# A change to a kernel

A Trainium2 kernel in raw Bass. Each change is traced through the code before it is run; then its result is given, and at the end why.

## The inputs

From the reference program:

~~~python
D_MODEL = 1024
BATCH = 1
SEQ = 256
DEPTH = 2
CHUNK = 64
Q_BLOCK = 128
HEAD_DIM = 64
D_MIX = D_MODEL
RET_HEADS = 6
RET_DIM = HEAD_DIM
DSA_HEADS = 5
DSA_DIM = HEAD_DIM
IDX_HEADS = 4
IDX_DIM = 64
DSA_TOPK_MAX = 256
DIFF_HEADS = 5
DIFF_QK_DIM = HEAD_DIM // 2
DIFF_V_DIM = 2 * DIFF_QK_DIM
D_RET = RET_HEADS * RET_DIM
D_DSA = DSA_HEADS * DSA_DIM
D_DIFF = DIFF_HEADS * DIFF_V_DIM
D_FF = 2816
N_BUCKETS = 32
MAX_DISTANCE = 128
N_BIAS_HEADS = DSA_HEADS + DIFF_HEADS
ROPE_BASE = 10000.0
LN_EPS = 1e-5
HEAD_NORM_EPS = 1e-6
DEEPNORM_ALPHA = (2 * DEPTH) ** 0.25
DEEPNORM_BETA = (8 * DEPTH) ** -0.25
IN_SPLITS = (D_RET, D_RET, D_RET, D_RET,
             D_DSA, D_DSA, D_DSA,
             IDX_HEADS * IDX_DIM, IDX_DIM, IDX_HEADS,
             2 * DIFF_HEADS * DIFF_QK_DIM, 2 * DIFF_HEADS * DIFF_QK_DIM, D_DIFF)
V_SEGMENTS = (2, 6, 12)
N_IN = sum(IN_SPLITS)
kernel_name = "hymba_style_retention_dsa_diffattn_macaron_deepnorm"
def setup_inputs(seed: int = 0) -> dict:
    key = jax.random.key(seed)
    ks = jax.random.split(key, 14)
    f32 = jnp.float32
    nrm = lambda k, shape: jax.random.normal(k, shape, f32)
    col_scale = jnp.concatenate([
        jnp.full((n,), DEEPNORM_BETA if i in V_SEGMENTS else 1.0, f32) for i, n in enumerate(IN_SPLITS)])
    return {
        "x": nrm(ks[0], (BATCH, SEQ, D_MODEL)),
        "w_in": nrm(ks[1], (DEPTH, D_MODEL, N_IN)) * (D_MODEL ** -0.5) * col_scale,
        "w_out": nrm(ks[2], (DEPTH, D_MIX, D_MODEL)) * (D_MIX ** -0.5) * DEEPNORM_BETA,
        "ffn1_wg": nrm(ks[3], (DEPTH, D_MODEL, D_FF)) * (D_MODEL ** -0.5),
        "ffn1_wu": nrm(ks[4], (DEPTH, D_MODEL, D_FF)) * (D_MODEL ** -0.5) * DEEPNORM_BETA,
        "ffn1_wd": nrm(ks[5], (DEPTH, D_FF, D_MODEL)) * (D_FF ** -0.5) * DEEPNORM_BETA,
        "ffn2_wg": nrm(ks[6], (DEPTH, D_MODEL, D_FF)) * (D_MODEL ** -0.5),
        "ffn2_wu": nrm(ks[7], (DEPTH, D_MODEL, D_FF)) * (D_MODEL ** -0.5) * DEEPNORM_BETA,
        "ffn2_wd": nrm(ks[8], (DEPTH, D_FF, D_MODEL)) * (D_FF ** -0.5) * DEEPNORM_BETA,
        "ln_g": 1.0 + 0.02 * nrm(ks[9], (DEPTH, 3, D_MODEL)),
        "ln_b": 0.02 * nrm(ks[10], (DEPTH, 3, D_MODEL)),
        "diff_lambda": 0.1 * nrm(ks[11], (DEPTH, 4, DIFF_QK_DIM)),
        "diff_subln_g": 1.0 + 0.02 * nrm(ks[12], (DEPTH, DIFF_V_DIM)),
        "rel_bias": 0.2 * nrm(ks[13], (N_BUCKETS, N_BIAS_HEADS)),
    }
def setup_inputs(seed=0):
    import zlib
    import numpy as np
    out = dict(_drawn_inputs(seed))
    spreads = {}
    factors = {'diff_subln_g': 8.0}
    for name, (base, spread) in spreads.items():
        noise = np.random.default_rng([zlib.crc32(name.encode()), seed]).standard_normal(out[name].shape)
        drawn = base * np.exp(spread * noise) if base else spread * noise
        out[name] = __import__('jax').numpy.asarray(drawn.astype(out[name].dtype))
    for name, factor in factors.items():
        out[name] = (out[name] * factor).astype(out[name].dtype)
    return out
~~~

## The kernel

This version passes the check below. Parts that the changes do not touch are left out, as marked.

~~~python
from contextlib import ExitStack
import concourse.bass as bass
from concourse import mybir
F32 = mybir.dt.float32
F32R = mybir.dt.float32r
ALU = mybir.AluOpType
ACT = mybir.ActivationFunctionType
AX_X = mybir.AxisListType.X
P = 128
SEQ = 256
TT = SEQ // P
D = 1024
KT = D // P
DFF = 2816
FT = DFF // P
DEPTH = 2
HD = 64
RET_HEADS, DSA_HEADS, IDX_HEADS, DIFF_HEADS = 6, 5, 4, 5
D_RET, D_DSA, D_DIFF = RET_HEADS * HD, DSA_HEADS * HD, DIFF_HEADS * HD
TOPK = SEQ // 4
N_BUCKETS = 32
N_BIAS = DSA_HEADS + DIFF_HEADS
LN_EPS = 1e-5
HEAD_NORM_EPS = 1e-6
ALPHA = (2 * DEPTH) ** 0.25
UC = 256
MAPW = 3 * P
# ... lines 28 to 32 left out
RG = 3 * D_RET
AQ = 4 * D_RET
# ... lines 35 to 40 left out
UNITS = [
    ("iq", IQ, 256, 0), ("ik", IK, 128, 0),
    ("aqk", AQ, 256, 0), ("aqk", AQ + 256, 256, 2), ("aqk", AQ + 512, 128, 4),
# ... lines 44 to 52 stand in the diff
DVE_KINDS = ("rg", "rqk")
DVE_UNITS = [u for u in range(NU) if UNITS[u][0] in DVE_KINDS]
ACT_UNITS = [u for u in range(NU) if UNITS[u][0] not in DVE_KINDS]
JOBS = {
    2: [("S", 0), ("S", 1)], 3: [("S", 2), ("S", 3)],
    8: [("S", 4), ("S", 5)], 9: [("S", 6), ("S", 7)],
    10: [("T", 0), ("T", 1), ("S", 8), ("S", 9)],
    11: [("V", 0), ("V", 1), ("T", 2), ("T", 3), ("S", 10), ("S", 11)],
    12: [("V", 2), ("V", 3), ("T", 4), ("S", 12)],
# ... lines 62 to 72 stand in the diff
DSA0, DIFF0, RET0 = IDX_HEADS, IDX_HEADS + DSA_HEADS, IDX_HEADS + DSA_HEADS + 2 * DIFF_HEADS
WO_TILES = [4, 5, 6, 7, 3, 2, 1, 0]
# ... lines 75 to 77 left out
FFN_GU = [0, FT + NU]
MIX_GU = FT
GU_LAYER = 2 * FT + NU
# ... lines 81 to 86 left out
def mixer_kernel(nc, x, w_in, w_out, ffn1_wg, ffn1_wu, ffn1_wd, ffn2_wg, ffn2_wu, ffn2_wd, ln_g, ln_b,
# ... lines 88 to 91 left out
    with ExitStack() as ctx:
        def sb(name, shape, dt=F32):
            return ctx.enter_context(nc.sbuf_tensor(name, shape, dt))
        def sem(name):
            return ctx.enter_context(nc.semaphore(name))
        xT_hi = sb("xT_hi", [P, KT, SEQ], F32R)
        xT_lo = sb("xT_lo", [P, KT, SEQ], F32R)
        resid = sb("resid", [P, TT, D])
        normed = sb("normed", [P, TT, D])
# ... lines 101 to 108 left out
        gainT = sb("gainT", [P, DEPTH * 3 * KT])
        shiftT = sb("shiftT", [P, DEPTH * 3 * KT])
        ident = sb("ident", [P, P])
        work = sb("work", [P, 8, MAPW])
        work_flat = work[:, :, :].rearrange("p a b -> p (a b)")
# ... lines 114 to 117 left out
        x32 = work_flat[:, 4 * MAPW:4 * MAPW + 4 * SEQ].rearrange("p (a b) -> p a b", a=4)
        stats = sb("stats", [P, TT, 2, 6])
# ... lines 120 to 135 left out
        rg = sb("rg", [P, TT, D_RET])
        nbias = sb("nbias", [P, N_BIAS, SEQ])
        decay = sb("decay", [P, RET_HEADS, SEQ])
        rot = sb("rot", [P, 2, SEQ])
        maps = work[:, 0:4, :]
        score = work[:, 4:6, :]
        mapsT = work[:, 6:8, :]
# ... lines 143 to 149 left out
        head_sum = sb("head_sum", [P, TT, RET_HEADS])
        head_var = sb("head_var", [P, TT, RET_HEADS])
        head_rstd = sb("head_rstd", [P, TT, RET_HEADS])
        lam_dot = sb("lam_dot", [P, DEPTH * 2])
        lam_exp = sb("lam_exp", [P, DEPTH, 2])
        lam_const = sb("lam_const", [P, 2, DEPTH])
        neg_lam = sb("neg_lam", [P, DEPTH])
        subln = sb("subln", [P, DEPTH, HD])
        early = rqkT[:, :, :].rearrange("p a b -> p (a b)")
        ln_rows = early[0:DEPTH * 3 * KT, 0:2 * P].rearrange("p (a b) -> p a b", a=2)
        rel_rows = early[0:N_BUCKETS, 2 * P:2 * P + N_BIAS]
        onehot = early[0:N_BUCKETS, 3 * P:3 * P + MAPW]
        lam_vecs = early[:, 8 * P:10 * P].rearrange("p (l a d) -> p l a d", l=DEPTH, a=4)
        lam_prod = early[:, 10 * P:11 * P].rearrange("p (l a d) -> p l a d", l=DEPTH, a=2)
# ... lines 164 to 175 stand in the diff
        tables_in = sem("tables_in")
        raw_gu_in = [sem(f"raw_gu_in{i}") for i in range(4)]
# ... lines 178 to 184 left out
        gu_used = sem("gu_used")
# ... lines 186 to 188 left out
        taken_act = sem("taken_act")
# ... lines 190 to 194 left out
        var_ready = sem("var_ready")
        rstd_ready = sem("rstd_ready")
# ... lines 197 to 203 stand in the diff
        logits_ready = sem("logits_ready")
        unsel_ready = sem("unsel_ready")
# ... lines 206 to 208 left out
        tanh_ready = sem("tanh_ready")
        swap_ready = sem("swap_ready")
        rot_ready = sem("rot_ready")
        t_mm = sem("t_mm")
        pT_ready = sem("pT_ready")
        retp_ready = sem("retp_ready")
        v_mm = sem("v_mm")
        o_taken = sem("o_taken")
# ... lines 217 to 220 left out
        ln_mm = sem("ln_mm")
        ln_taken = sem("ln_taken")
# ... lines 223 to 228 left out
        class Links:
            def __init__(self, eng, s):
                self.eng, self.s, self.n, self.base = eng, s, 0, 0
            def __call__(self, ins):
# ... lines 233 to 238 stand in the diff
            return l * WD_LAYER + g + 1 + CREDIT
        def gu_landed(l, slot, uses):
# ... lines 241 to 263 left out
        def psum_taken(l, g):
            if g < FT:
                return taken_dve, hidden_count(l, 0, g)
            if g < MIX_GU + NU:
                u = g - MIX_GU
                if u in ACT_UNITS:
                    return taken_act, l * len(ACT_UNITS) + ACT_UNITS.index(u) + 1
                return taken_dve, l * TAKEN_DVE_LAYER + FT + DVE_UNITS.index(u) + 1 + CREDIT
            return taken_dve, hidden_count(l, 1, g - MIX_GU - NU)
        block = ctx.enter_context(nc.Block())
        @block.sync
        def _(sp):
            def load_gu_ffn(l, which, pair0, i):
# ... lines 277 to 280 left out
                for half, w in enumerate((wg[which], wu[which])):
                    sp.dma_start(raw_gu[:, 2 * slot + half, :].rearrange("p (k c) -> p k c", c=UC),
                                 w[l].rearrange("(k p) c -> p k c", p=P)[:, :, bass.ds(col, UC)],
                                 ).then_inc(raw_gu_in[2 * slot + half], 16)
# ... lines 285 to 313 left out
            sp.dma_start(resid[:, :, :], x[0].rearrange("(t p) d -> p t d", p=P)).then_inc(x_in, 16)
# ... lines 315 to 331 left out
            sp.wait_ge(resid_ready, 3 * DEPTH + 1)
            sp.dma_start(out[0].rearrange("(t p) d -> p t d", p=P), resid[:, :, :]).then_inc(out_done, 16)
# ... lines 334 to 336 left out
        def _(pe):
            def three(out_ap, a_hi, a_lo, b_hi, b_lo, start, stop, last=None):
                pe.matmul(out_ap, a_hi, b_hi, start=start, stop=False)
# ... lines 340 to 346 stand in the diff
                        xT_wait(norm, k)
                    a = off + k * cols
                    last = three(ps[:, bank, col0:col0 + SEQ], gu_hi[:, g2, a:a + P], gu_lo[:, g2, a:a + P],
                                 xT_hi[:, k, :], xT_lo[:, k, :], k == 0, k == KT - 1)
                return last
            def project_N(g2, first, width, cols, bank, col0):
                for t in range(TT):
                    for k in range(KT):
                        a = k * cols + first
                        tok = slice(t * P, (t + 1) * P)
                        last = three(ps[:, bank, col0 + t * width:col0 + (t + 1) * width],
# ... lines 358 to 360 left out
            def ffn_up(l, which, f0, i, norm=None):
                g = FFN_GU[which] + f0
                pe.wait_ge(gu_ready, gu_count(l, g) + i * 4)
                s, v = psum_taken(l, g - 2)
                pe.wait_ge(s, v + i * 4)
                b = g % 2
                project_T(b, 0, P, BANK_GU + b, 0, norm)
                project_T(b, KT * P, P, BANK_GU + b, SEQ).then_inc(gu_used, 1)
            def down(l, g, i, first, last_tile, a_hi, a_lo, norm):
                w = g % 2
                for t in range(TT):
# ... lines 372 to 378 stand in the diff
                if not last_tile:
                    last.then_inc(wd_used, 1)
                else:
                    pe.matmul(ps[0:1, BANK_GU, 0:1], ident[0:1, 0:1], ident[0:1, 0:1], start=True,
# ... lines 383 to 389 left out
            def transposes_x(n, src, ready):
                for t in range(TT):
                    ready(t)
                    for k in range(KT):
                        last = pe.transpose(ps[:, BANKS_X[k // 2], (k % 2) * SEQ + t * P:(k % 2) * SEQ + (t + 1) * P],
# ... lines 395 to 405 stand in the diff
                        g = FFN_WD[which] + f0 - 1
# ... lines 407 to 411 left out
            def norm_out(l, j):
                n = 3 * l + j
                transposes_x(n + 1, normed, lambda t: pe.wait_ge(normed_ready, 2 * n + t + 1))
            def map_blocks():
                return [(0, 0, 0), (P, 1, 0), (2 * P, 1, 1)]
            def scores(l, n):
                bank = BANK_S + n % 2
# ... lines 419 to 429 left out
                base = HD * (h % 2)
# ... lines 431 to 442 left out
            def transposes_p(l, n):
# ... lines 444 to 451 left out
                for c, _, _ in map_blocks():
                    last = pe.transpose(ps[:, BANK_T + n % 2, c:c + P], maps[:, slot, c:c + P], ident[:, :])
                last.then_inc(t_mm, 1)
            def product_v(l, n):
                if n < 10:
                    pe.wait_ge(pT_ready, l * 10 + n + 1)
                    v, h = (av, n) if n < DSA_HEADS else (dv, n - DSA_HEADS)
                    if n == DSA_HEADS:
                        pe.wait_ge(o_taken, 3 * l + 1)
                else:
# ... lines 462 to 480 stand in the diff
                    pe.wait_ge(mix_ready, l * KT + n - 1)
                for t in range(TT):
                    c = t * P
                    last = pe.transpose(ps[:, BANK_GU + n % 2, c:c + P], mixed[:, t, k * P:(k + 1) * P],
                                        ident[:, :])
# ... lines 486 to 492 left out
            def mixer(l):
                for u, (kind, _, cols, _) in enumerate(UNITS):
                    g = MIX_GU + u
                    b = g % 2
                    bank = BANK_GU + b
                    pe.wait_ge(gu_ready, gu_count(l, g))
                    pe.wait_ge(*psum_taken(l, g - 2))
# ... lines 500 to 508 left out
                    for job, n in JOBS.get(u, []):
                        if job == "S":
                            if n == 0:
                                pe.wait_ge(taken_act, l * len(ACT_UNITS) + 2)
                            if n == DSA0:
                                pe.wait_ge(taken_act, l * len(ACT_UNITS) + 5)
                            if n == DIFF0:
                                pe.wait_ge(taken_act, l * len(ACT_UNITS) + 10)
                            if n == DIFF0 + 6:
                                pe.wait_ge(taken_act, l * len(ACT_UNITS) + 11)
# ... lines 519 to 523 left out
                        elif job == "T":
# ... lines 525 to 531 left out
                        wo_down(l, n)
            pe.sem_inc(gu_used, CREDIT)
# ... lines 534 to 545 stand in the diff
                mixer(l)
                norm_out(l, 1)
                ffn(l, 1)
                if l < DEPTH - 1:
                    norm_out(l, 2)
        @block.scalar
        def _(act):
            def hi_gu_ffn(l, which, f0, i):
# ... lines 554 to 556 left out
                for half in range(2):
                    act.wait_ge(raw_gu_in[2 * slot + half],
# ... lines 559 to 601 left out
                next_units(1)
            def x_out(n, lj):
# ... lines 604 to 610 stand in the diff
                    else:
                        c = lj * KT + k
                        ins = act.activation(x32[:, k % 4, :], src, ACT.Identity, bias=shiftT[:, c:c + 1],
                                             scale=gainT[:, c:c + 1])
                    ins.then_inc(x32_ready, 1)
            def evict(l, u):
                kind, _, cols, at = UNITS[u]
                g = MIX_GU + u
                bank = BANK_GU + g % 2
                act.wait_ge(gu_used, gu_count(l, g))
                tiles = ps[:, bank, :].rearrange("p (j s) -> p j s", j=2)
# ... lines 622 to 629 left out
                elif kind in ("aqk", "dqk"):
# ... lines 631 to 634 left out
                    else:
                        for hk in range(2 * at, 2 * at + 2 * (cols // P)):
                            src = tiles[HD * (hk % 2):HD * (hk % 2) + HD, hk // 2 - at, :]
                            h = hk % 5
                            dst = (qT if hk < 5 else kT)[HD * (h % 2):HD * (h % 2) + HD, h // 2, :]
                            last = act.mul(dst, src, scale) if hk < 5 else act.copy(dst, src)
                elif kind == "rg":
                    act.activation(rg[:, :, at:at + cols], sides, ACT.Tanh, scale=0.5).then_inc(tanh_ready, 1)
# ... lines 643 to 645 left out
                else:
                    dst = {"av": av, "dv": dv, "rv": rv}[kind]
                    last = act.copy(dst[:, :, at:at + cols], sides)
                last.then_inc(taken_act, 1)
            def job_of(l, job, n):
# ... lines 651 to 663 left out
                elif job == "T":
                    act.wait_ge(t_mm, l * 10 + n + 1)
                    if n >= 2:
                        act.wait_ge(v_mm, l * 16 + n - 1)
                    act.copy(mapsT[:, n % 2, :], ps[:, BANK_T + n % 2, 0:MAPW]).then_inc(pT_ready, 1)
            def mixer(l):
# ... lines 670 to 681 left out
                act.wait_ge(gu_used, gu_count(l, MIX_GU + NU - 1))
                for n in range(KT):
                    k = WO_TILES[n]
                    act.wait_ge(mixT_mm, l * KT + n + 1)
                    act.copy(mixT_hi[:, k, :], ps[:, BANK_GU + n % 2, 0:SEQ]
                             ).then_inc(mix_hi_ready, 1)
                    if n == 1:
# ... lines 689 to 695 stand in the diff
            act.dma_start(ln_rows[:, 1, :], ln_b.rearrange("l j (k p) -> (l j k) p", p=P)).then_inc(params_in, 16)
            act.dma_start(rel_rows, rel_bias).then_inc(params_in, 16)
            act.dma_start(onehot, c_onehot).then_inc(params_in, 16)
# ... lines 699 to 701 left out
            def next_after_ffn(l, which):
                if which == 0:
                    return lambda u: hi_gu_mix(l, u)
                if l < DEPTH - 1:
# ... lines 706 to 720 left out
        def _(dve):
            link = Links(dve, dve_link)
            tt = dve.tensor_tensor
            stt = dve.scalar_tensor_tensor
            def lo(dst, raw, hi):
                return tt(dst, raw, hi.bitcast(F32), ALU.subtract)
            def lo_gu_ffn(l, which, f0, i):
                g = FFN_GU[which] + f0
                pair0, pos = f0 // 2, f0 % 2
                slot, _, _ = ffn_slot(which, pair0)
                dve.wait_ge(gu_hi_ready, gu_count(l, g) - CREDIT + i * 4)
                for half in range(2):
                    c = slice(half * KT * P, (half + 1) * KT * P)
                    last = lo(gu_lo[:, g % 2, c].rearrange("p (k c) -> p k c", c=P),
                              raw_gu[:, 2 * slot + half, :].rearrange("p (k c) -> p k c", c=UC)
                              [:, :, pos * P:(pos + 1) * P],
                              gu_hi[:, g % 2, c].rearrange("p (k c) -> p k c", c=P))
                last.then_inc(gu_ready, 1)
            def lo_gu_mix(l, u):
# ... lines 740 to 743 left out
                lo(gu_lo[:, g % 2, 0:n], raw_gu[:, slot, 0:n], gu_hi[:, g % 2, 0:n]).then_inc(gu_ready, 1)
            def lo_wd_ffn(l, which, f0, i):
# ... lines 746 to 748 left out
                lo(wd_lo[:, g % 2, :], raw_wd[:, slot, f0 % 2, :], wd_hi[:, g % 2, :]).then_inc(wd_ready, 1)
            def lo_wd_mix(l, n):
                g = WO_WD + n
                slot, _ = wo_slot(n // 2)
                pos = WO_TILES[n] - WO_PAIRS[n // 2]
                dve.wait_ge(wd_hi_ready, wd_count(l, g) - CREDIT)
                lo(wd_lo[:, g % 2, :], raw_wd[:, slot, pos, :], wd_hi[:, g % 2, :]).then_inc(wd_ready, 1)
            def hidden(l, which, f0, i):
                g = FFN_GU[which] + f0
                bank = ps[:, BANK_GU + g % 2, :]
# ... lines 759 to 761 left out
                link(stt(hid[:, b, :], th[:, b, :], 1.0, bank[:, 0:SEQ], ALU.add, ALU.mult))
                link(stt(hid[:, b, :], hid[:, b, :], 0.25, bank[:, SEQ:2 * SEQ], ALU.mult, ALU.mult))
                wd_g = FFN_WD[which] + f0
                dve.wait_ge(wd_used, wd_count(l, wd_g - 2) + i * 4)
# ... lines 766 to 771 stand in the diff
                with dve.Fori(0, (FT - 2) // 4) as i:
                    link.base = i * LINKS_FFN_PASS
                    for f0 in range(1, 5):
                        hidden(l, which, f0 - 1, i)
                        lo_gu_ffn(l, which, f0 + 1, i)
                        lo_wd_ffn(l, which, f0, i)
# ... lines 778 to 783 stand in the diff
                hidden(l, which, FT - 1, 0)
                next_units(1)
            def norm_sums(l, j):
                n = 3 * l + j
                dve.wait_ge(resid_ready, n + 1)
                for t in range(TT):
# ... lines 790 to 798 stand in the diff
                        finish_norm(l, j, 0)
                finish_norm(l, j, 1)
            def finish_norm(l, j, t):
                n = 3 * l + j
# ... lines 803 to 818 stand in the diff
                        ).then_inc(taken_dve, 1)
                elif kind == "rqk":
                    dve.wait_ge(gu_used, gu_count(l, g))
                    r = at // 2
                    if l > 0 or r > 0:
                        dve.wait_ge(rot_ready, 3 * l + r)
                    tiles = bank.rearrange("p (j s) -> p j s", j=2)
                    tt(rqkT[:, at:at + 2, :], tiles, rot[:, 0:1, :].broadcast_to([P, 2, SEQ]), ALU.mult)
                    for q in range(4):
                        a, b = 32 * q, 32 * (q ^ 1)
                        last = tt(rot_swap[b:b + 32, :, :], tiles[a:a + 32],
# ... lines 830 to 833 left out
            def job_of(l, job, n):
# ... lines 835 to 847 left out
                elif job == "S" and n < RET0:
# ... lines 849 to 856 left out
                    if free is not None:
                        dve.wait_ge(t_mm, l * 10 + free)
                    for t in range(TT):
                        c = slice(t * P, t * P + (t + 1) * P)
                        last = dve.tensor_tensor_reduce(
                            out=maps[:, n % 4, c], in0=ps[:, BANK_S + n % 2, c], in1=table[t], scale=1.0,
                            scalar=3.4e38, op0=ALU.add, op1=ALU.min, accum_out=nmax[:, e, t:t + 1])
                    last.then_inc(logits_ready, 1)
# ... lines 865 to 876 stand in the diff
                elif job == "V" and n == 9:
                    diff_out(l)
            def combine(l, h):
# ... lines 880 to 882 left out
                link(dve.reciprocal(rsums[:, e0:e0 + 2, :], psums[:, e0:e0 + 2, :]))
                link(tt(comb[:, h, :], psums[:, e0, :], rsums[:, e0 + 1, :], ALU.mult))
                link(dve.tensor_scalar(comb[:, h, :], comb[:, h, :], neg_lam[:, l:l + 1], None, ALU.mult))
                for t in range(TT):
                    c = slice(t * P, t * P + (t + 1) * P)
# ... lines 888 to 894 left out
            def dsa_out(l):
                dve.wait_ge(v_mm, l * 16 + DSA_HEADS)
# ... lines 897 to 902 left out
                dve.sem_inc(o_taken, 1)
                dve.sem_inc(mixed_ready, 1)
            def diff_out(l):
                dve.wait_ge(v_mm, l * 16 + 10)
                r0 = rsums[:, DSA_HEADS:DSA_HEADS + 2 * DIFF_HEADS, :].rearrange("p (h m) t -> p h m t", m=2)
                dst = mixed[:, :, D_RET + D_DSA:D]
# ... lines 909 to 913 left out
                dve.sem_inc(o_taken, 1)
                tmp = head_tmp[:, :, 0:D_DIFF]
                link(tt(tmp, dst, dst, ALU.mult))
                dve.tensor_reduce(head_var[:, :, 0:DIFF_HEADS], heads_of(tmp, DIFF_HEADS), axis=AX_X, op=ALU.add
                                  ).then_inc(var_ready, 1)
                dve.wait_ge(rstd_ready, pow_count(l, 2))
                link(tt(heads_of(dst, DIFF_HEADS), heads_of(dst, DIFF_HEADS),
                        spread(head_rstd[:, :, 0:DIFF_HEADS], HD), ALU.mult))
                link(tt(dst.rearrange("p t (h d) -> p (t h) d", d=HD) if False else heads_of(dst, DIFF_HEADS),
                        heads_of(dst, DIFF_HEADS),
                        subln[:, l, :].unsqueeze(1).unsqueeze(1).broadcast_to([P, TT, DIFF_HEADS, HD]), ALU.mult))
                dve.sem_inc(mixed_ready, 1)
            def ret_centre(l):
# ... lines 927 to 945 stand in the diff
                dve.wait_ge(rstd_ready, pow_count(l, 3))
                link(tt(heads_of(dst, RET_HEADS), heads_of(dst, RET_HEADS), spread(head_rstd[:, :, :], HD), ALU.mult))
                dve.sem_inc(mixed_ready, 1)
            def topk_round(l, r):
                src, dst = score[:, r % 2, :], score[:, (r + 1) % 2, :]
                for t in range(TT):
                    c = slice(t * P, t * P + (t + 1) * P)
                    last = dve.max(best8[:, t, :], src[:, c])
                link(last)
# ... lines 955 to 961 left out
            def mixer(l):
                for u in range(NU + 1):
# ... lines 964 to 972 left out
                    for job, n in JOBS.get(u - 1, []):
                        if job == "V" and n in (DSA_HEADS - 1, 9):
# ... lines 975 to 978 left out
                    if ("V", DSA_HEADS - 1) in JOBS.get(u - 1, []):
                        dsa_out(l)
                    if ("V", 9) in JOBS.get(u - 1, []):
                        diff_out(l)
                    for h in range(DIFF_HEADS):
# ... lines 984 to 1020 stand in the diff
                if l < DEPTH - 1:
                    return lambda u: lo_gu_ffn(l + 1, 0, u, 0)
                return lambda u: None
# ... lines 1024 to 1030 stand in the diff
                    dve.tensor_reduce(lam_dot[:, :].rearrange("p (l m) -> p l m", m=2), lam_prod[:, :, :, :],
                                      axis=AX_X, op=ALU.add).then_inc(lam_dot_ready, 1)
                    dve.wait_ge(lam_exp_ready, 1)
                    link(tt(neg_lam[:, :], lam_exp[:, :, 1], lam_exp[:, :, 0], ALU.subtract))
                    link(tt(neg_lam[:, :], neg_lam[:, :], lam_const[:, 0, :], ALU.add))
                    for d in range(DEPTH):
                        last = dve.tensor_scalar(subln[:, d, :], subln[:, d, :], lam_const[:, 1, d:d + 1], None,
                                                 ALU.mult)
                    link(last)
                    dve.wait_ge(bias_in, 16)
# ... lines 1041 to 1051 stand in the diff
            tt = pool.tensor_tensor
            def load_gain(n):
                l, j = divmod(n, 3)
                pool.dma_start(gain[:, :], ln_g[l, j:j + 1, :].broadcast_to([P, D])).then_inc(gain_in, 16)
                pool.dma_start(shift[:, :], ln_b[l, j:j + 1, :].broadcast_to([P, D])).then_inc(gain_in, 16)
            def root(dst, ve, src, scale, eps, n, which):
# ... lines 1058 to 1074 stand in the diff
                tt(resid[:, :, :], resid[:, :, :], shift[:, :].unsqueeze(1).broadcast_to([P, TT, D]), ALU.add
                   ).then_inc(resid_ready, 1)
                if n < 3 * DEPTH - 1:
                    pool.wait_ge(resid_ready, n + 2)
                    load_gain(n + 1)
            def head_root(l, n_heads, scale, eps, which):
# ... lines 1081 to 1083 left out
                link(pool.tensor_scalar(head_var[:, :, 0:n_heads], head_var[:, :, 0:n_heads], scale, eps,
# ... lines 1085 to 1104 left out
            pool.dma_start(decay[:, :, :], c_decay).then_inc(tables_in, 16)
            pool.dma_start(lam_const[:, :, :], c_lambda).then_inc(tables_in, 16)
            pool.dma_start(lam_vecs[:, :, :, :].rearrange("p l a d -> p (l a d)"),
                           diff_lambda.rearrange("(o l) a d -> o (l a d)", o=1)
                           .broadcast_to([P, DEPTH * 4 * HD // 2])).then_inc(tables_in, 16)
            pool.dma_start(subln[:, :, :].rearrange("p l d -> p (l d)"),
                           diff_subln_g.rearrange("(o l) d -> o (l d)", o=1).broadcast_to([P, DEPTH * HD])
                           ).then_inc(tables_in, 16)
# ... lines 1113 to 1119 stand in the diff
            pool.dma_start(diag_rows, diag_dram.rearrange("(o c) -> o c", o=1).broadcast_to([P, N_BIAS * MAPW])
                           ).then_inc(diag_out, 16)
            pool.wait_ge(diag_out, 32)
            pool.dma_start(nbias[:, :, :], bass.AP(diag_rows.tensor, P - 1,
                                                   [[N_BIAS * MAPW - 1, P], [MAPW, N_BIAS], [1, SEQ]])
                           ).then_inc(bias_in, 16)
            pool.wait_ge(bias_in, 16)
            for l in range(DEPTH):
# ... lines 1128 to 1133 left out
def shape_constants():
# ... lines 1135 to 1138 left out
    half, exact = N_BUCKETS // 2, N_BUCKETS // 4
# ... lines 1140 to 1143 left out
    onehot = (np.arange(N_BUCKETS)[:, None] == bucket[None, :]).astype(f)
# ... lines 1145 to 1152 left out
    decay = dec[:, 0:P, :].transpose(1, 0, 2)
# ... lines 1154 to 1171 left out
~~~

## The check

Each version is built for the chip and then run in the instruction-level simulator with its race detector on. The run must end, and the outputs must be finite and agree with the reference within bounds. A version can fail by a data race, a semaphore race, a deadlock, NaN or inf, wrong values, a read of memory that it has not written, or a refusal by the build. The simulator fills memory that was never written with NaN and refuses most reads of bytes that still belong to an earlier tile. The race detector takes semaphore waits and drains, with what follows from them, as order. Queue order serves between TensorE's matmuls and transposes, except in the row-tile case below; on another engine it does not order a compute instruction's write after an earlier compute instruction's read, whatever the distance. It also counts as data races, when nothing orders them, two engines on one PSUM bank and 32-partition quadrant, reads included; two matmuls from different row tiles of one tiling mode into one bank and quadrant; and two Pool instructions in which different Q7 cores both read or both write the same 16 partitions, the cores being counted from each operand's start partition. A wait on an engine's compute instruction covers its earlier compute instructions. Most reads of SBUF or PSUM bytes last written under another tensor's name are refused, padding included.

## Change 1, to the kernel above

~~~diff
--- before.py
+++ after.py
@@ -44,9 +44,9 @@
     ("av", AV, 128, 0), ("av", AV + 128, 96, 128), ("av", AV + 224, 96, 224),
     ("dqk", DQ, 256, 0), ("dqk", DQ + 256, 256, 2), ("dqk", DQ + 512, 128, 4),
     ("dv", DV, 160, 0), ("dv", DV + 160, 160, 160),
-    ("rg", RG, 192, 0), ("rg", RG + 192, 192, 192),
     ("rqk", RQ, 256, 0), ("rqk", RQ + 256, 256, 2), ("rqk", RQ + 512, 256, 4),
     ("rv", RV, 192, 0), ("rv", RV + 192, 192, 192),
+    ("rg", RG, 192, 0), ("rg", RG + 192, 192, 192),
 ]
 NU = len(UNITS)
 T_KINDS = ("iq", "ik", "aqk", "dqk", "rqk")
@@ -62,11 +62,10 @@
     13: [("V", 4), ("T", 5), ("S", 13), ("S", 14)],
     14: [("V", 5), ("T", 6), ("S", 15), ("S", 16)],
     15: [("V", 6), ("T", 7), ("S", 17), ("S", 18)],
-    16: [("V", 7), ("T", 8)],
-    17: [("V", 8), ("T", 9)],
-    18: [("V", 9), ("S", 19), ("S", 20)],
-    19: [("S", 21), ("S", 22), ("V", 10), ("V", 11), ("S", 23), ("S", 24),
-         ("V", 12), ("V", 13), ("V", 14), ("V", 15)],
+    16: [("V", 7), ("T", 8), ("S", 19), ("S", 20)],
+    17: [("V", 8), ("T", 9), ("S", 21), ("S", 22)],
+    18: [("V", 9), ("V", 10), ("V", 11), ("S", 23), ("S", 24)],
+    19: [("V", 12), ("V", 13), ("V", 14), ("V", 15)],
 }
 TOPK_ROUNDS = {4: [0], 5: [1, 2], 6: [3, 4], 7: [5, 6], 8: [7]}
 NMAP = IDX_HEADS + DSA_HEADS + 2 * DIFF_HEADS + RET_HEADS
@@ -164,12 +163,13 @@
         diag = nbias_sel[0:N_BIAS, 0, :]
         diag_dram = nc.dram_tensor("bias_by_distance", [N_BIAS * MAPW], F32).ap()
         diag_rows = nc.dram_tensor("bias_rows", [P, N_BIAS * MAPW], F32).ap()
-        head_tmp = work_flat[:, 0:TT * D_RET].rearrange("p (t c) -> p t c", t=TT)
+        head_tmp = work_flat[:, 4 * MAPW:4 * MAPW + TT * D_RET].rearrange("p (t c) -> p t c", t=TT)
         mixT_hi, mixT_lo = xT_hi, xT_lo
         mixed = normed
         ps = ctx.enter_context(nc.psum_tensor("ps", [P, 8, 512], F32))
-        BANK_GU, BANK_Y, BANK_S, BANK_T, BANK_O = 0, 2, 2, 4, 6
-        BANKS_X = [6, 7, 2, 3]
+        BANK_GU, BANK_S, BANK_T, BANK_O, BANK_RET = 0, 2, 4, 6, 4
+        BANKS_Y = [2, 3, 6, 7]
+        BANKS_X = [4, 5, 2, 3]
         x_in = sem("x_in")
         ident_in = sem("ident_in")
         params_in = sem("params_in")
@@ -197,7 +197,6 @@
         normed_ready = sem("normed_ready")
         xT_ps = sem("xT_ps")
         x32_ready = sem("x32_ready")
-        xh_ready = sem("xh_ready")
         xT_ready = sem("xT_ready")
         s_mm = sem("s_mm")
         rel_ready = sem("rel_ready")
@@ -233,6 +232,11 @@
                 self.n += 1
                 ins.then_inc(self.s, 1)
                 self.eng.wait_ge(self.s, self.base + self.n)
+            def later(self, ins):
+                self.n += 1
+                ins.then_inc(self.s, 1)
+            def wait_back(self, n):
+                self.eng.wait_ge(self.s, self.base + self.n - n)
         def gu_count(l, g):
             return l * GU_LAYER + g + 1 + CREDIT
         def wd_count(l, g):
@@ -340,7 +344,7 @@
                 pe.matmul(out_ap, a_hi, b_lo, start=False, stop=False)
                 return pe.matmul(out_ap, a_lo, b_hi, start=False, stop=stop)
             def xT_wait(n, k):
-                pe.wait_ge(xT_ready, n * KT + k + 1)
+                pe.wait_ge(xT_ready, (n * KT + k) // 2 + 1)
             def project_T(g2, off, cols, bank, col0, norm=None):
                 for k in range(KT):
                     if norm is not None:
@@ -372,7 +376,7 @@
                     tok = slice(t * P, (t + 1) * P)
                     for half in range(2):
                         c = slice(half * 512, (half + 1) * 512)
-                        last = three(ps[:, BANK_Y + 2 * t + half, :], a_hi[:, tok], a_lo[:, tok],
+                        last = three(ps[:, BANKS_Y[2 * t + half], :], a_hi[:, tok], a_lo[:, tok],
                                      wd_hi[:, w, c], wd_lo[:, w, c], first, last_tile)
                     if last_tile:
                         last.then_inc(y_ready, 1)
@@ -395,11 +399,19 @@
                                             src[:, t, k * P:(k + 1) * P], ident[:, :])
                         if t == TT - 1:
                             last.then_inc(xT_ps, 1)
+            def tables():
+                pe.wait_ge(params_in, 16 * 4)
+                for i in range(2):
+                    pe.transpose(ps[:, 4, i * P:i * P + DEPTH * 3 * KT], ln_rows[:, i, :],
+                                 ident[0:DEPTH * 3 * KT, 0:DEPTH * 3 * KT])
+                pe.matmul(ps[0:N_BIAS, 5, 0:MAPW], rel_rows, onehot, start=True, stop=True).then_inc(ln_mm, 1)
             def ffn(l, which):
                 norm = 3 * l + 2 * which
                 ffn_up(l, which, 0, 0, norm)
                 ffn_up(l, which, 1, 0)
                 ffn_down(l, which, 0, 0, norm)
+                if l == 0 and which == 0:
+                    tables()
                 with pe.Fori(0, (FT - 2) // 4) as i:
                     for f0 in range(2, 6):
                         ffn_up(l, which, f0, i)
@@ -462,19 +474,20 @@
                     pe.wait_ge(retp_ready, l * RET_HEADS + n - 10 + 1)
                     v, h = rv, n - 10
                     if n == 10:
-                        pe.wait_ge(o_taken, 3 * l + 2)
                         pe.wait_ge(taken_act, (l + 1) * len(ACT_UNITS))
                 cols = slice(h * HD, (h + 1) * HD)
-                pT = mapsT[:, n % 2, :]
-                pe.matmul(ps[:, BANK_O, cols], pT[:, 0:P], v[:, 0, cols], start=True, stop=True)
-                pe.matmul(ps[:, BANK_O + 1, cols], pT[:, P:2 * P], v[:, 0, cols], start=True, stop=False)
-                pe.matmul(ps[:, BANK_O + 1, cols], pT[:, 2 * P:3 * P], v[:, 1, cols],
+                pT = mapsT[:, n % 2, :] if n < 10 else maps[:, (RET0 + h) % 4, :]
+                bank = BANK_O if n < 10 else BANK_RET
+                pe.matmul(ps[:, bank, cols], pT[:, 0:P], v[:, 0, cols], start=True, stop=True)
+                pe.matmul(ps[:, bank + 1, cols], pT[:, P:2 * P], v[:, 0, cols], start=True, stop=False)
+                pe.matmul(ps[:, bank + 1, cols], pT[:, 2 * P:3 * P], v[:, 1, cols],
                           start=False, stop=True).then_inc(v_mm, 1)
             def mix_T(l, n):
                 k = WO_TILES[n]
                 if n == 0:
                     pe.wait_ge(mixed_ready, 3 * l + 2)
-                    pe.wait_ge(taken_act, (l + 1) * len(ACT_UNITS))
+                if n < 2:
+                    pe.wait_ge(*psum_taken(l, MIX_GU + NU - 2 + n))
                 if n == 5:
                     pe.wait_ge(mixed_ready, 3 * l + 3)
                 if n >= 2:
@@ -534,12 +547,6 @@
             pe.sem_inc(wd_used, CREDIT)
             pe.wait_ge(ident_in, 16)
             transposes_x(0, resid, lambda t: pe.wait_ge(x_in, 16))
-            pe.wait_ge(params_in, 16 * 4)
-            for i in range(2):
-                last = pe.transpose(ps[:, 4, i * P:i * P + DEPTH * 3 * KT], ln_rows[:, i, :],
-                                    ident[0:DEPTH * 3 * KT, 0:DEPTH * 3 * KT])
-            last = pe.matmul(ps[0:N_BIAS, 5, 0:MAPW], rel_rows, onehot, start=True, stop=True)
-            last.then_inc(ln_mm, 1)
             for l in range(DEPTH):
                 ffn(l, 0)
                 norm_out(l, 0)
@@ -604,7 +611,7 @@
                 for k in range(KT):
                     act.wait_ge(xT_ps, n * KT + (k | 1) + 1)
                     if n * KT + k >= 4:
-                        act.wait_ge(xT_ready, n * KT + k - 3)
+                        act.wait_ge(xT_ready, (n * KT + k - 4) // 2 + 1)
                     src = ps[:, BANKS_X[k // 2], (k % 2) * SEQ:(k % 2 + 1) * SEQ]
                     if lj is None:
                         ins = act.copy(x32[:, k % 4, :], src)
@@ -689,7 +696,7 @@
                         hi_wd_mix(l, 2)
                     if n >= 3:
                         hi_wd_mix(l, n)
-                    if n == 4:
+                    if n == 5:
                         hi_gu_ffn(l, 1, 1, 0)
             act.dma_start(ident[:, :], c_ident).then_inc(ident_in, 16)
             act.dma_start(ln_rows[:, 0, :], ln_g.rearrange("l j (k p) -> (l j k) p", p=P)).then_inc(params_in, 16)
@@ -766,6 +773,11 @@
                 link(dve.tensor_copy(hid_hi[:, b, :], hid[:, b, :]))
                 dve.sem_inc(taken_dve, 1)
                 lo(hid_lo[:, b, :], hid[:, b, :], hid_hi[:, b, :]).then_inc(hid_ready, 1)
+            def tables():
+                dve.wait_ge(ln_mm, 1)
+                dve.tensor_copy(gainT[:, :], ps[:, 4, 0:DEPTH * 3 * KT])
+                dve.tensor_copy(shiftT[:, :], ps[:, 4, P:P + DEPTH * 3 * KT])
+                dve.tensor_scalar(diag, ps[0:N_BIAS, 5, 0:MAPW], -1.0, None, ALU.mult).then_inc(ln_taken, 1)
             def ffn(l, which, next_units):
                 lo_wd_ffn(l, which, 0, 0)
                 before = link.n
@@ -778,6 +790,8 @@
                 assert link.n - before == LINKS_FFN_PASS
                 link.base = 0
                 link.n = before + (FT - 2) // 4 * LINKS_FFN_PASS
+                if l == 0 and which == 0:
+                    tables()
                 hidden(l, which, FT - 2, 0)
                 next_units(0)
                 lo_wd_ffn(l, which, FT - 1, 0)
@@ -790,9 +804,13 @@
                     dve.wait_ge(y_ready, 2 * n + t + 1)
                     for half in range(2):
                         c = slice(half * 512, (half + 1) * 512)
-                        link(stt(normed[:, t, c], resid[:, t, c], ALPHA, ps[:, BANK_Y + 2 * t + half, :],
-                                 ALU.mult, ALU.add))
-                        link(dve.bn_stats(stats[:, t, half, :], normed[:, t, c]))
+                        link.later(stt(normed[:, t, c], resid[:, t, c], ALPHA, ps[:, BANKS_Y[2 * t + half], :],
+                                       ALU.mult, ALU.add))
+                    for half in range(2):
+                        c = slice(half * 512, (half + 1) * 512)
+                        link.wait_back(1)
+                        link.later(dve.bn_stats(stats[:, t, half, :], normed[:, t, c]))
+                    link.wait_back(0)
                     dve.bn_aggr(mean_var[:, t, :], stats[:, t, :, :].rearrange("p a b -> p (a b)")
                                 ).then_inc(var_ready, 1)
                     if t == 1:
@@ -803,16 +821,18 @@
                 dve.wait_ge(rstd_ready, pow_count(l, {0: 0, 1: 4, 2: 6}[j] + t))
                 dve.tensor_scalar(normed[:, t, :], normed[:, t, :], mean_var[:, t, 0:1], rstd[:, t:t + 1],
                                   ALU.subtract, ALU.mult).then_inc(normed_ready, 1)
-            def x_lo(n):
-                for k in range(KT):
-                    dve.wait_ge(xh_ready, n * KT + k + 1)
-                    lo(xT_lo[:, k, :], x32[:, k % 4, :], xT_hi[:, k, :]).then_inc(xT_ready, 1)
+            def x_split(n):
+                for k in range(0, KT, 2):
+                    s = k % 4
+                    dve.wait_ge(x32_ready, n * KT + k + 2)
+                    link(dve.tensor_copy(xT_hi[:, k:k + 2, :], x32[:, s:s + 2, :]))
+                    lo(xT_lo[:, k:k + 2, :], x32[:, s:s + 2, :], xT_hi[:, k:k + 2, :]).then_inc(xT_ready, 1)
             def evict(l, u):
                 kind, _, cols, at = UNITS[u]
                 g = MIX_GU + u
                 bank = ps[:, BANK_GU + g % 2, :]
                 if kind == "rg":
-                    r = (u - DVE_UNITS[0])
+                    r = at // cols
                     dve.wait_ge(tanh_ready, 2 * l + r + 1)
                     stt(rg[:, :, at:at + cols], rg[:, :, at:at + cols], 1.0,
                         bank[:, 0:TT * cols].rearrange("p (t c) -> p t c", t=TT), ALU.add, ALU.mult
@@ -865,12 +885,12 @@
                 elif job == "S":
                     h = n - RET0
                     dve.wait_ge(s_mm, l * NMAP + n + 1)
-                    if h >= 2:
-                        dve.wait_ge(v_mm, l * 16 + 10 + h - 1)
-                    else:
-                        dve.wait_ge(v_mm, l * 16 + 8 + h + 1)
-                    tt(mapsT[:, h % 2, 0:SEQ], ps[:, BANK_S + n % 2, 0:SEQ], decay[:, h, :], ALU.mult)
-                    tt(mapsT[:, h % 2, SEQ:MAPW], ps[:, BANK_S + n % 2, SEQ:MAPW], decay[:, h, 0:P], ALU.mult
+                    if h in (0, 2):
+                        dve.wait_ge(t_mm, l * 10 + 9 + h // 2)
+                    elif h >= 4:
+                        dve.wait_ge(v_mm, l * 16 + 10 + h - 3)
+                    tt(maps[:, n % 4, 0:SEQ], ps[:, BANK_S + n % 2, 0:SEQ], decay[:, h, :], ALU.mult)
+                    tt(maps[:, n % 4, SEQ:MAPW], ps[:, BANK_S + n % 2, SEQ:MAPW], decay[:, h, 0:P], ALU.mult
                        ).then_inc(retp_ready, 1)
                 elif job == "V" and n == DSA_HEADS - 1:
                     dsa_out(l)
@@ -927,19 +947,21 @@
                 dve.wait_ge(v_mm, l * 16 + 16)
                 dst = mixed[:, :, 0:D_RET]
                 for t in range(TT):
-                    last = dve.tensor_reduce(head_sum[:, t, :], ps[:, BANK_O + t, 0:D_RET]
+                    last = dve.tensor_reduce(head_sum[:, t, :], ps[:, BANK_RET + t, 0:D_RET]
                                              .rearrange("p (h d) -> p h d", d=HD), axis=AX_X, op=ALU.add)
                 link(last)
                 link(dve.tensor_scalar(head_sum[:, :, :], head_sum[:, :, :], 1.0 / HD, None, ALU.mult))
                 for t in range(TT):
                     last = tt(dst[:, t, :].rearrange("p (h d) -> p h d", d=HD),
-                              ps[:, BANK_O + t, 0:D_RET].rearrange("p (h d) -> p h d", d=HD),
+                              ps[:, BANK_RET + t, 0:D_RET].rearrange("p (h d) -> p h d", d=HD),
                               head_sum[:, t, :].unsqueeze(2).broadcast_to([P, RET_HEADS, HD]), ALU.subtract)
                 link(last)
                 dve.sem_inc(o_taken, 1)
                 link(tt(head_tmp[:, :, :], dst, dst, ALU.mult))
                 dve.tensor_reduce(head_var[:, :, :], heads_of(head_tmp[:, :, :], RET_HEADS), axis=AX_X, op=ALU.add
                                   ).then_inc(var_ready, 1)
+            def ret_gate(l):
+                dst = mixed[:, :, 0:D_RET]
                 link(stt(dst, dst, 0.5, rg[:, :, :], ALU.mult, ALU.mult))
             def ret_finish(l):
                 dst = mixed[:, :, 0:D_RET]
@@ -984,37 +1006,35 @@
                         if ("T", DSA_HEADS + h) in JOBS.get(u, []):
                             combine(l, h)
                 dve.wait_ge(gu_used, gu_count(l, MIX_GU + NU - 1))
-                def mix_lo(n):
+                def mix_split(n):
                     k = WO_TILES[n]
                     dve.wait_ge(mix_hi_ready, l * KT + n + 1)
                     tt(mixT_lo[:, k, :], ps[:, BANK_GU + n % 2, 0:SEQ],
                        mixT_hi[:, k, :].bitcast(F32), ALU.subtract).then_inc(mix_ready, 1)
-                mix_lo(0)
-                mix_lo(1)
+                mix_split(0)
+                mix_split(1)
+                ret_centre(l)
                 lo_wd_mix(l, 2)
-                ret_centre(l)
-                mix_lo(2)
-                mix_lo(3)
+                mix_split(2)
+                mix_split(3)
+                ret_gate(l)
+                lo_wd_mix(l, 3)
                 ret_finish(l)
-                lo_wd_mix(l, 3)
-                mix_lo(4)
-                lo_gu_ffn(l, 1, 1, 0)
+                mix_split(4)
                 lo_wd_mix(l, 4)
                 for n in range(5, KT):
-                    mix_lo(n)
+                    mix_split(n)
                     lo_wd_mix(l, n)
+                    if n == 5:
+                        lo_gu_ffn(l, 1, 1, 0)
             def pow_count(l, n):
                 return 8 * l + n + 1
             dve.sem_inc(gu_ready, CREDIT)
             dve.sem_inc(wd_ready, CREDIT)
             dve.sem_inc(taken_dve, CREDIT)
             lo_gu_ffn(0, 0, 0, 0)
-            x_lo(0)
+            x_split(0)
             lo_gu_ffn(0, 0, 1, 0)
-            dve.wait_ge(ln_mm, 1)
-            dve.tensor_copy(gainT[:, :], ps[:, 4, 0:DEPTH * 3 * KT])
-            dve.tensor_copy(shiftT[:, :], ps[:, 4, P:P + DEPTH * 3 * KT])
-            dve.tensor_scalar(diag, ps[0:N_BIAS, 5, 0:MAPW], -1.0, None, ALU.mult).then_inc(ln_taken, 1)
             def next_after_ffn(l, which):
                 if which == 0:
                     return lambda u: lo_gu_mix(l, u)
@@ -1024,7 +1044,7 @@
             for l in range(DEPTH):
                 ffn(l, 0, next_after_ffn(l, 0))
                 norm_sums(l, 0)
-                x_lo(3 * l + 1)
+                x_split(3 * l + 1)
                 if l == 0:
                     dve.wait_ge(tables_in, 16 * 5)
                     link(tt(lam_prod[:, :, :, :], lam_vecs[:, :, 0:4:2, :], lam_vecs[:, :, 1:4:2, :], ALU.mult))
@@ -1041,11 +1061,11 @@
                     link(dve.memset(nbias[0:HD, DSA_HEADS:N_BIAS, SEQ - HD:SEQ], UNSEEN))
                 mixer(l)
                 norm_sums(l, 1)
-                x_lo(3 * l + 2)
+                x_split(3 * l + 2)
                 ffn(l, 1, next_after_ffn(l, 1))
                 norm_sums(l, 2)
                 if l < DEPTH - 1:
-                    x_lo(3 * l + 3)
+                    x_split(3 * l + 3)
         @block.gpsimd
         def _(pool):
             link = Links(pool, pool_link)
@@ -1058,17 +1078,11 @@
                 pool.wait_ge(var_ready, which + 1)
                 link(pool.tensor_scalar(ve, src, scale, eps, ALU.mult, ALU.add))
                 tt(dst, ve, minus_half[:, 0:n], ALU.pow).then_inc(rstd_ready, 1)
-            def x_hi(n):
-                for k in range(KT):
-                    pool.wait_ge(x32_ready, n * KT + k + 1)
-                    pool.tensor_copy(xT_hi[:, k, :], x32[:, k % 4, :]).then_inc(xh_ready, 1)
             def norm(l, j):
                 n = 3 * l + j
                 for t in range(TT):
                     root(rstd[:, t:t + 1], var_eps[:, t:t + 1], mean_var[:, t, 1:2], 1.0, LN_EPS, 1,
                          8 * l + {0: 0, 1: 4, 2: 6}[j] + t)
-                if n < 3 * DEPTH - 1:
-                    x_hi(n + 1)
                 pool.wait_ge(gain_in, 32 * (n + 1))
                 pool.wait_ge(normed_ready, 2 * n + 2)
                 link(tt(resid[:, :, :], normed[:, :, :], gain[:, :].unsqueeze(1).broadcast_to([P, TT, D]), ALU.mult))
@@ -1113,7 +1127,6 @@
             link(pool.memset(minus_half[:, :], -0.5))
             pool.wait_ge(x_in, 16)
             pool.sem_inc(resid_ready, 1)
-            x_hi(0)
             pool.wait_ge(ln_taken, 1)
             pool.dma_start(diag_dram.rearrange("(h c) -> h c", c=MAPW), diag).then_inc(diag_out, 16)
             pool.wait_ge(diag_out, 16)
~~~

### Trace

1. Hunks in order.
 - UNITS: rg moves behind rv, so rqk = 13–15, rv = 16–17, rg = 18–19.
 - JOBS: retention scores S19–S24 go to units 16–18, V10–V15 to 18–19.
 - `head_tmp` moves to column 4*MAPW of `work_flat`. Banks: Y = [2,3,6,7], X = [4,5,2,3], new BANK_RET = 4 (and 5).
 - `xh_ready` goes; `Links` gains `later` and `wait_back`; `xT_ready` counts pairs.
 - `tables()` on PE and DVE moves into the first FFN.
 - `product_v` takes retention maps from `maps`, drops an `o_taken` wait; `mix_T` waits on `psum_taken`.
 - ACT: slot wait in `x_out` by pairs; `hi_gu_ffn` at n == 5.
 - DVE: `norm_sums` links, `x_split`, rg index, retention S job, `ret_gate` split off, tail reordered. Pool: `x_hi` removed.

2. Unit order. ACT_UNITS are 0–12, 16, 17: still 15, and the PE thresholds 2, 5, 10, 11 name units below 13, whose places are the same. DVE_UNITS become 13, 14, 15, 18, 19, and `psum_taken` uses their index. `r = at // cols` gives 0 and 1, so `tanh_ready` waits are 2l+1 and 2l+2, as ACT increments. Closed.

3. Does `mix_T` overwrite an unread unit? n=0 writes bank 0 and waits for u=18, n=1 writes bank 1 and waits for u=19. MIX_GU = 22 is even, so the banks match. Those are rg units released by DVE after its `stt`, which itself waits for ACT's tanh. Closed.

4. Retention slots, RET0 = 19: h=0..5 take maps slots 3, 0, 1, 2, 3, 0. Last softmax users: n=15, 16 (slots 3, 0) for diff head 3, transposed by T8; n=17, 18 (slots 1, 2) for T9. h=0 waits `t_mm` ≥ 10l+9, so T0–T8 are done; h=2 waits 10l+10, so T9 too. h=1 and h=3 follow these waits in DVE order. h=4 reuses slot 3 after `v_mm` ≥ 16l+11, which is V10; h=5 reuses slot 0 after 16l+12, which is V11. `product_v` reads `(RET0 + h) % 4`, the same slots. Combines precede their T, so maps are finished by then.

5. Could the new schedule deadlock? PE at u=16: T8, S19, S20. DVE in iteration 17 handles them with T8 issued already. At u=17: T9 then S21, S22, handled in iteration 18. At u=18: V9, V10, V11, S23, S24; V10 and V11 need the two retention products of iteration 17. DVE iteration 19 takes S23 with V10 issued before it. At u=19, V12, V13 use iteration 18 and V14, V15 iteration 19. No cycle on the printed waits. The entry wait for retention scores on rqk sits in lines left out; nothing printed ties it to rg.

6. Banks 4, 5 for retention: T8 is in bank 4 and T9 in bank 5, read by ACT. V9 waits `pT_ready` 10l+10 before V10 on PE, so both copies are done. Diff outputs in banks 6, 7 are no longer overwritten by V10, so the dropped `o_taken` wait is not missed. V10 still waits `taken_act` for rv. Start flags: each head's group closes before the next opens, in order on PE; the Trainium skill's PSUM page says `first_mm` clears bits and not data, so earlier columns stay.

7. Y banks in `wo_down`: 2, 3 were last read by DVE for S23/S24, ordered by `retp_ready` before V15. 6, 7 were read by `diff_out`, ordered by `mixed_ready` 3l+2. `ret_centre` reads 4, 5 meanwhile, which Y does not touch. X transposes use 4, 5, 2, 3 after `normed_ready` 2n+1; that increment follows all Y reads of both tiles, since `finish_norm(l, j, 0)` is called at t == 1, and follows `ret_centre`. The next FFN's first `down` follows `project_T` with every xT pair ready, hence after ACT read banks 2, 3.

8. `tables()`: PE writes banks 4, 5 after the first `ffn_up`, whose xT waits cover ACT's reads of n=0. DVE reads after `ln_mm`; the next PE write there waits `normed_ready`, later on DVE. Does Pool's `ln_taken` wait block the first FFN? Its printed FFN lines need no Pool increment now that `x_hi` is gone. gainT readers at n=1 follow `normed_ready` and then `xT_ps`. Closed.

9. `x_split`, n=0: pairs wait `x32_ready` 2, 4, 6, 8 and increment `xT_ready` to 1..4. PE k=0,1 wait 1; k=6,7 wait 4; n=1, k=0 waits 5. ACT at k=4 waits (4-4)//2+1 = 1, the pair in slots 0, 1; at n=1, k=0 waits 3, the pair 4, 5. The copy to `xT_hi` is linked before `lo` reads it. SBUF to SBUF on VectorE is legal.

10. `norm_sums`: two `later` bring the count to N+2; `wait_back(1)` waits N+1, the first `stt`. After bn_stats the count is N+3 and `wait_back(1)` waits N+2, the second `stt`. `wait_back(0)` waits N+4. The Trainium skill's VectorE page says a read right after a write on DVE can be stale with no semaphore between them; each has it. Increments all come from DVE, whose queue is strict FIFO. The FFN link assertion spans no such call.

11. `head_tmp` spans columns 1536 to 2304: the score rows, ending exactly where mapsT begins. Topk ends with `TOPK_ROUNDS` at unit 8, long before `diff_out`; x32 of the next norm is written after `normed_ready`. Between `diff_out` and `ret_centre`, the `rstd_ready` wait covers the reduce. Maps under live retention products are no longer hit.

12. Tail: is `lo_wd_mix(3)` before `ret_finish` circular? It needs ACT's `hi_wd_mix` at n=3, which needs weight slot 1 released by `wo_down(1)`. `mix_T(5)`, the one waiting for `ret_finish`, comes four tiles later; with two GU banks `wo_down(1)` plausibly precedes it, though the interleaving line is left out. Both engines process gu after tile 5 in the same order. `ret_gate` comes before the rstd product, as before, and its inputs are linked in `ret_centre`.

13. Every printed count and bank agrees. The riskiest new access is retention writing maps slots 3 and 0 behind T8, closed by `dve.wait_ge(t_mm, l * 10 + 9 + h // 2)`. Left-out score waits remain a small doubt. The forecast is a pass.

Verdict before the run: it passes the check (chance of passing: 82 in 100).

### Result

The version passed the check.

## Why change 1 passed

A near version failed with a data race:

~~~text
PsumBankConflict: PSUM bank conflict (core 0): PE WRITE(ps) and the earlier Activation READ(ps) both use PSUM bank 1, partitions 0-31, and nothing orders them: the earlier instruction is Activation instruction #182 and engine PE is only synchronized with Activation instructions through #181.
Prior Instruction I-5229 : ACT Activation wait:S[gu_used]>=46 out=[dt.float32@rg_set+192:[[768, 128], [384, 2], [1, 192]]] in=[dt.float32@ps_set+512:[[4096, 128], [1, 384]], 0, 0.5, 0] func=ActivationFunctionType.Tanh  update:S[tanh_ready]++1
[cut]
~~~

From that version to this one:

~~~diff
--- before.py
+++ after.py
@@ -487,5 +487,6 @@
                 if n == 0:
                     pe.wait_ge(mixed_ready, 3 * l + 2)
-                    pe.wait_ge(taken_act, (l + 1) * len(ACT_UNITS))
+                if n < 2:
+                    pe.wait_ge(*psum_taken(l, MIX_GU + NU - 2 + n))
                 if n == 5:
                     pe.wait_ge(mixed_ready, 3 * l + 3)
~~~

The change moves the `rg` units to the end of `UNITS`, so the two GU banks that `mix_T` overwrites now hold `rg` results. ACT reads such a bank for `Tanh`, incrementing only `tanh_ready`; DVE then reads it in the `stt` that increments `taken_dve`. `taken_act` does not count these units.

The near version kept `pe.wait_ge(taken_act, (l + 1) * len(ACT_UNITS))` in `mix_T`. That covers the `rv` units, now 16 and 17, and says nothing of 18 and 19. The message names exactly this: a PE write to bank 1 against an ACT `Tanh` read writing `rg_set+192`, the second `rg` unit (u = 19), unordered.

This version has `pe.wait_ge(*psum_taken(l, MIX_GU + NU - 2 + n))` for n < 2. For n = 0 and 1 it gives units 18 and 19, banks 0 and 1, and the `taken_dve` count of their `stt`. DVE reaches that `stt` after `dve.wait_ge(tanh_ready, 2 * l + r + 1)`, so the wait orders both readers. The rule, from the check and the PSUM page, is that two engines on one bank and quadrant need order, reads included. In the old order `rv` came last, and the `taken_act` wait covered it.

On a chip. No chip run of this version is shown, and a pass in the simulator leaves that open.

The trace in hindsight. The forecast was right. Step 3 decided it: `mix_T` n = 0 and 1 wait for units 18 and 19 through DVE's `stt`, which waits for the tanh; step 2 had checked `r = at // cols` for that wait. Step 5 left the entry wait for retention scores to left-out lines, and step 12 called the order of `wo_down(1)` plausible on a left-out line; the pass settles both for this run. Step 12's remark on the gu order rests on printed lines: ACT's `hi_gu_ffn(l, 1, 1, 0)` and DVE's `lo_gu_ffn(l, 1, 1, 0)` both stand after tile 5. The final step ranked the retention `maps` slots as riskiest; the near version's run shows the GU banks were a proven one.

To carry over. When units that share PSUM banks are reordered, recheck each later wait that stood for the last units: it must cover, directly or through another engine's wait, every reader of the new last ones' banks.
